# A change to a kernel

A Trainium2 kernel in Tile. Each change is traced through the code before it is run; then its result is given, and at the end why.

## The inputs

From the reference program:

~~~python
D_MODEL = 1024
BATCH = 1
SEQ = 256
DEPTH = 2
CHUNK = 64
Q_BLOCK = 128
MEM_LEN = 256
A_HEADS = 8
A_HEAD_DIM = 64
A_LEFT_CHUNKS = 8
A_BAND = (A_LEFT_CHUNKS + 1) * CHUNK
A_REL_MIN = -(CHUNK - 1)
A_REL_MAX = 256
A_REL_SIZE = A_REL_MAX - A_REL_MIN + 1
B_HEADS = 8
B_Q_LORA = 384
B_KV_LORA = 256
B_NOPE = 64
B_ROPE = 32
B_V = 64
ROPE_BASE = 10000.0
C_HEADS = 8
C_HEAD_DIM = 64
N_BRANCHES = 3
BRANCH_WIDTH = 512
A_COLS = 3 * A_HEADS * A_HEAD_DIM
B_COLS = B_Q_LORA + B_KV_LORA + B_ROPE
C_COLS = 3 * C_HEADS * C_HEAD_DIM
GATE_COLS = N_BRANCHES * D_MODEL
IN_COLS = A_COLS + B_COLS + C_COLS + C_HEADS + GATE_COLS
XA_HEADS = 4
XA_HEAD_DIM = 128
FFN_HIDDEN = ((8 * D_MODEL // 3 + 255) // 256) * 256
LN_EPS = 1e-5
RMS_EPS = 1e-6
CTX_LEN = 256
GRID_W = 64
A_WIDTH = 512
A_GROUPS = 4
CHUNK_2 = 128
B_QK_DIM = 64
B_V_DIM = 2 * B_QK_DIM
B_WIDTH = B_HEADS * B_V_DIM
QK_COLS = 2 * B_HEADS * B_QK_DIM
ROPE_THETA = 10000.0
C_WIDTH = 512
CONV_W = 3
N_BRANCH = 3
A_U = 0
def setup_inputs(seed=0):
    out = dict(first_inputs(seed))
    for name, value in second_inputs(seed + 1).items():
        if name != "x":
            out[name + "_2"] = value
    return out
def setup_inputs(seed=0):
    import zlib
    import numpy as np
    out = dict(_drawn_inputs(seed))
    spreads = {}
    factors = {'b_gate': 8.0,
     'b_q_norm': 8.0,
     'b_kv_norm': 8.0,
     'norm1_g_2': 4.497,
     'norm2_g_2': 18.791,
     'sgu_ln_g_2': 49.944,
     'sgu_b_2': 49.648,
     'q_norm_g_2': 29.551,
     'k_norm_g_2': 34.774,
     'lam_q1_2': 3.299,
     'lam_k1_2': 200.0,
     'lam_q2_2': 6.346,
     'lam_k2_2': 200.0,
     'subln_g_2': 200.0,
     'ffn_conv_b_2': 20.447}
    for name, (base, spread) in spreads.items():
        noise = np.random.default_rng([zlib.crc32(name.encode()), seed]).standard_normal(out[name].shape)
        drawn = base * np.exp(spread * noise) if base else spread * noise
        out[name] = __import__('jax').numpy.asarray(drawn.astype(out[name].dtype))
    for name, factor in factors.items():
        out[name] = (out[name] * factor).astype(out[name].dtype)
    return out
~~~

## The kernel

This version passes the check below. Parts that the changes do not touch are left out, as marked.

~~~python
import math
from contextlib import ExitStack
import concourse.bass as bass
import concourse.tile as tile
from concourse import mybir
from concourse._compat import with_exitstack
F32 = mybir.dt.float32
F32R = mybir.dt.float32r
I32 = mybir.dt.int32
AF = mybir.ActivationFunctionType
ALU = mybir.AluOpType
AX = mybir.AxisListType
PSUM = bass.MemoryType.PSUM
DRAM = bass.MemoryType.DRAM
L = 2
D = 1024
S = 256
FF1 = 2816
FF2 = 2816
NEG = -1e30
ALPHA = (2 * L) ** 0.25
@with_exitstack
def body(ctx: ExitStack, tc: tile.TileContext, A: dict, out: bass.AP):
    nc = tc.nc
    V = nc.vector
    SC = nc.scalar
    PE = nc.tensor
    GP = nc.gpsimd
    cst = ctx.enter_context(tc.tile_pool(name="cst", bufs=1))
    xp = ctx.enter_context(tc.tile_pool(name="xp", bufs=1))
    sm = ctx.enter_context(tc.tile_pool(name="sm", bufs=1))
    dp = ctx.enter_context(tc.tile_pool(name="dp", bufs=1, space=DRAM))
    SP = 4
    SP2 = 4
    cfg = {"narrow": True, "pt": 3, "rate": 0, "due": 0}
    fence = {}
    wp = ctx.enter_context(tc.tile_pool(name="wp", bufs=1))
    xc = ctx.enter_context(tc.tile_pool(name="xc", bufs=1))
    pp = ctx.enter_context(tc.tile_pool(name="pp", bufs=1, space=PSUM))
    BANKS = {"g": 4, "m": 2}
    def bank(tag):
        return pp.tile([128, 512], F32, name="acc_" + tag, tag=tag, bufs=BANKS[tag])
    def bank_pair():
        t = pp.tile([128, 1024], F32, name="acc_s", tag="s", bufs=1)
        return [t[:, 0:512], t[:, 512:1024]]
    def small(n=8, tag="sm"):
        if tag == "sq":
            return sm.tile([128, 8], F32, name="sq", tag="sq", bufs=4)
        if tag == "sa":
            return sm.tile([128, 8], F32, name="sa", tag="sa", bufs=24)
        if n > 8:
            return sm.tile([128, 16], F32, name="sm16", tag="sm16", bufs=8)
        return sm.tile([128, 8], F32, name="sm", tag="sm", bufs=32)
    def bank_g():
        return bank("g")
    def bank_m():
        return bank("m")
    def v3(ap, n):
        return ap.rearrange("p (a b) -> p a b", b=n)
    def behind(eng, ins):
        if eng in fence:
            tc.add_manual_dep(ins.ins, fence[eng].ins.name,
                              mybir.DependencyInfo(mybir.DependencyClass.NoSync, mybir.DependencyReason.DATA),
                              reason="conversions behind the norms")
    def wload(kt, n, srcs):
        raw = wp.tile([128, 1024], F32, name="raw", tag="raw", bufs=3)
        r3 = v3(raw[:, :kt * n], n)
        for c0, ap in srcs:
            w = ap.shape[1]
            cfg["load"] = nc.sync.dma_start(out=r3[:, :, c0:c0 + w], in_=ap.rearrange("(k p) n -> p k n", p=128))
        hi = wp.tile([128, 1024], F32R, name="whi", tag="whi", bufs=4)
        lo = wp.tile([128, 1024], F32R, name="wlo", tag="wlo", bufs=4)
        behind("A", SC.copy(hi[:, :kt * n], raw[:, :kt * n]))
        behind("D", V.tensor_sub(lo[:, :kt * n], raw[:, :kt * n], hi[:, :kt * n]))
        cfg["due"] += cfg["rate"]
        if cfg["due"] >= 1:
            cfg["due"] -= 1
            next(cfg["gen"], None)
        return v3(hi[:, :kt * n], n), v3(lo[:, :kt * n], n)
    def mm3(acc, sh, sl, mh, ml, first, last):
        PE.matmul(acc, sh, mh, start=first, stop=False)
        PE.matmul(acc, sh, ml, start=False, stop=False)
        PE.matmul(acc, sl, mh, start=False, stop=last)
    def gemm_N(xT, tbs, W, c0, n, emit, kt=8, extra=None, tail=0, ahead=None):
        accs = {}
        kper = min(2, kt)
        w0 = n if extra is None else n - extra.shape[1]
        def load(k):
            kn = min(kper, kt - k)
            rows = slice(k * 128, (k + kn) * 128)
            srcs = [(0, W[rows, c0:c0 + w0])]
            if extra is not None:
                srcs.append((w0, extra[rows, :]))
            return k, kn, wload(kn, n, srcs)
        def mult(tile_, tb):
            k, kn, (wh, wl) = tile_
            if tb not in accs:
                accs[tb] = bank("g")
            s = slice(tb * 128, tb * 128 + 128)
            for j in range(kn):
                kk = k + j
                mm3(accs[tb][:, :n], xT[0][:, kk, s], xT[1][:, kk, s], wh[:, j, :], wl[:, j, :], kk == 0, kk == kt - 1)
        ks = list(range(0, kt, kper))
        tail = min(tail, len(ks))
        for k in ks[:len(ks) - tail]:
            t = load(k)
            if k == 0 and ahead is not None:
                ahead()
            for tb in tbs:
                mult(t, tb)
        held = [load(k) for k in ks[len(ks) - tail:]]
        for tb in tbs:
            for t in held:
                mult(t, tb)
            emit(tb, accs[tb][:, :n])
    def gemm_T(xT, ntok, W, c0, ncb, kt=8, halves=0, major=0):
        per = 2 if kt == 4 else 1
        nb = 512 // ntok
        acc = None
        for cb in range(ncb):
            if ntok == 256 and kt == 8 and cfg["narrow"]:
                if cb % 2 == 0:
                    ws = [wload(4, 256, [(0, W[k * 128:(k + 4) * 128, c0 + cb * 128:c0 + cb * 128 + 256])]) for k in (0, 4)]
                blocks = [(ws[kk // 4][0][:, kk % 4, o:o + 128], ws[kk // 4][1][:, kk % 4, o:o + 128])
                          for o in (128 * (cb % 2),) for kk in range(8)]
            else:
                if cb % per == 0:
                    wh, wl = wload(kt, 128 * per, [(0, W[0:kt * 128, c0 + cb * 128:c0 + (cb + per) * 128])])
                o = 128 * (cb % per)
                blocks = [(wh[:, kk, o:o + 128], wl[:, kk, o:o + 128]) for kk in range(kt)]
            if cb % nb == 0:
                acc = v3(bank_g(), ntok)
            j = cb % nb
            cuts = [slice(0, ntok)] if cb >= halves else [slice(ntok // 2, ntok), slice(0, ntok // 2)]
            for cut in cuts:
                steps = [(i, kk) for kk in range(kt) for i in range(3)]
                if cb < major:
                    steps.sort()
                for n, (i, kk) in enumerate(steps):
                    wi, xi = ((0, 0), (0, 1), (1, 0))[i]
                    PE.matmul(acc[:, j, cut], blocks[kk][wi], xT[xi][:, kk, cut], start=n == 0, stop=n == len(steps) - 1)
            if j == nb - 1:
                yield cb - j, nb, acc
    def rsqrt(src, n, mul, eps, tag="sm"):
        v = small(tag=tag)[:, :n]
        V.tensor_scalar(out=v, in0=src, scalar1=mul, scalar2=eps, op0=ALU.mult, op1=ALU.add)
        return rsqrt_of(v, n, tag)
# ... lines 148 to 170 left out
    def split(dst, ps, scale=None):
        hi, lo = dst
        if scale is None:
            SC.copy(hi, ps)
            cfg["split"] = V.tensor_sub(lo, ps, hi)
        elif isinstance(scale, float):
            SC.activation(out=hi, in_=ps, func=AF.Copy, scale=scale)
            V.scalar_tensor_tensor(out=lo, in0=ps, scalar=scale, in1=hi, op0=ALU.mult, op1=ALU.subtract)
        else:
            SC.mul(hi, ps, scale)
            V.scalar_tensor_tensor(out=lo, in0=ps, scalar=scale, in1=hi, op0=ALU.mult, op1=ALU.subtract)
    def bcast_load(t, row):
        nc.sync.dma_start(out=t, in_=row.to_broadcast([128, row.shape[1]]))
    ident = cst.tile([128, 128], F32, name="ident")
    pick = cst.tile([128, 129], F32R, name="pick")
    cond = cst.tile([128, 8, 2], F32, name="cond")
    def to_T(nat, dst, tb, ks=(0, 4), tag="m"):
        pair_ = bank_pair() if tag == "m" and len(ks) == 2 and tb % 2 == 0 else None
        for k in ks:
            ps = bank(tag) if pair_ is None else pair_[k // 4]
            p3 = v3(ps, 128)
            for j in range(4):
                PE.transpose(p3[:, j, :], nat[:, (k + j) * 128:(k + j + 1) * 128], ident)
            s = slice(tb * 128, tb * 128 + 128)
            split((dst[0][:, k:k + 4, s], dst[1][:, k:k + 4, s]), p3)
    def columns(P, name, parts, dst=None):
        n = sum(ap.shape[0] for ap in parts)
        t = P.tile([n, 128], F32, name=name + "r", tag=name + "r")
# ... lines 199 to 204 left out
        if dst is None:
            dst = P.tile([128, n], F32, name=name, tag=name)
        SC.copy(dst, tp[:, 0:n])
        return dst
    def rows128(ap):
        return ap.rearrange("(c p) -> c p", p=128)
    def xt_tile():
        return xp.tile([128, 2, 8, 256], F32R, name="xT", tag="xT", bufs=2)
    def pair(t):
        return t[:, 0], t[:, 1]
    p1 = ExitStack()
    xo = p1.enter_context(tc.tile_pool(name="p1", bufs=1))
    def x_tile():
        return xp.tile([128, 1024], F32, name="x", tag="x", bufs=2)
    def kv_tile():
        return xo.tile([128, 1024], F32, name="kv", tag="kv", bufs=8)
    x = [x_tile() for _ in range(2)]
    xT = xt_tile()
    def load_x(k):
        for tb in range(2):
            cs = slice(k * 128, k * 128 + 512)
            nc.sync.dma_start(out=x[tb][:, cs], in_=A["x"][0, tb * 128:(tb + 1) * 128, cs])
        for tb in range(2):
            to_T(x[tb], pair(xT), tb, ks=(k,))
    nc.sync.dma_start(out=ident, in_=A["c_ident"])
    load_x(0)
    tri = xo.tile([128, 128], F32, name="tri")
    cmask = xo.tile([128, 128], F32, name="cmask")
    ones = xo.tile([128, 128], F32, name="ones")
    bcos = xo.tile([128, 2, 16], F32, name="bcos")
    bsin = xo.tile([128, 2, 16], F32, name="bsin")
    def constants():
# ... lines 237 to 239 left out
        posi = xo.tile([128, 2], I32, name="posi")
        nc.sync.dma_start(out=posi, in_=A["positions"].rearrange("o (b p) -> p (o b)", p=128))
        invf = xo.tile([128, 16], F32, name="invf")
        bcast_load(invf, A["c_invf"])
        halfpi = xo.tile([128, 1], F32, name="halfpi")
# ... lines 245 to 247 left out
        ang = xo.tile([128, 32], F32, name="ang")
        kk_ = xo.tile([128, 32], F32, name="kk")
        for tb in range(2):
            V.tensor_scalar(out=v3(ang, 16)[:, tb, :], in0=invf, scalar1=posf[:, tb:tb + 1], scalar2=None, op0=ALU.mult)
        MAGIC = 12582912.0
# ... lines 253 to 283 left out
    def transpose_bank(P, s2d, n=4, bufs=None):
        ps = bank_m()
        p3 = v3(ps, 128)
        for j in range(n):
            PE.transpose(p3[:, j, :], s2d[:, j * 128:(j + 1) * 128], ident)
        pt = P.tile([128, 512], F32, name="pt", tag="pt", bufs=bufs or cfg["pt"])
        SC.copy(pt[:, :n * 128], ps[:, :n * 128])
        return v3(pt, 128)
    def branch_attention(P, score, pv, scale, bias, msk, y):
        late = []
        for qb, hs in ((0, range(8)), (1, range(4)), (1, range(4, 8))):
# ... lines 295 to 302 left out
            for e in range(2):
                s = P.tile([128, 512], F32, name="sp", tag="sp", bufs=SP)
# ... lines 305 to 308 left out
            def finish(qb=qb, hs=hs, hsets=hsets, nh=nh, sps=sps):
                pts = [transpose_bank(P, s) for s in sps]
                ops = v3(bank_m()[:, :nh * 128], 128)
                nkt = qb + 1
                for i in range(nh):
                    for kt in range(nkt):
                        for e in (1, 0):
                            PE.matmul(ops[64 * e:64 * e + 64, i, :], pv(hsets[e][i], kt), pts[e][:, i * nkt + kt, :],
                                      start=kt == 0, stop=kt == nkt - 1)
                p0 = hs[0] // 2
                qs = slice(qb * 128, qb * 128 + 128)
                split((y[0][:, p0:p0 + nh, qs], y[1][:, p0:p0 + nh, qs]), ops)
            late.append(finish)
            if len(late) > 1:
                late.pop(0)()
        late.pop()()
    def evac_T(dst, gen):
        for i, (cb, nb, ps) in enumerate(gen):
            V.tensor_copy(dst[:, cb:cb + nb, :], ps)
    def layer_norm(tb, r, st, gt, bt):
        mv = small()[:, :2]
        V.bn_aggr(out=mv, in_=st)
        rstd = rsqrt(mv[:, 1:2], 1, 1.0, 1e-5)
        for hh in range(2):
            cs = slice(hh * 512, (hh + 1) * 512)
            V.scalar_tensor_tensor(out=r[:, cs], in0=r[:, cs], scalar=mv[:, 0:1], in1=gt[:, cs],
                                   op0=ALU.subtract, op1=ALU.mult)
            cfg["ln"] = V.scalar_tensor_tensor(out=r[:, cs], in0=r[:, cs], scalar=rstd, in1=bt[:, cs],
                                               op0=ALU.mult, op1=ALU.add)
    def post_norm(P, lhs, W, kt, x, gname, bname, l, want_T=True, filler=None, tile_=None, mid=None):
        gt, bt = [tile_() if tile_ else P.tile([128, 1024], F32, name="ln", tag="ln", bufs=2) for _ in range(2)]
        bcast_load(gt, A[gname][l:l + 1, :])
        bcast_load(bt, A[bname][l:l + 1, :])
        st = [small(12)[:, :12].rearrange("p (a b) -> p a b", b=6) for _ in range(2)]
        emits = []
        for c in range(2):
            def emit(tb, ps, c=c):
                cs = slice(c * 512, (c + 1) * 512)
                V.scalar_tensor_tensor(out=x[tb][:, cs], in0=x[tb][:, cs], scalar=ALPHA, in1=ps,
                                       op0=ALU.mult, op1=ALU.add)
                V.bn_stats(out=st[tb][:, c, :], in_=x[tb][:, cs])
            if kt > 4:
                gemm_N(lhs, (0, 1), W, c * 512, 512, emit, kt=kt, tail=4 if c else 0)
            else:
                emits.append(emit)
            if mid is not None and c == 0:
                mid()
        if kt == 4:
            ws = [[wload(2, 512, [(0, W[k * 128:(k + 2) * 128, c * 512:c * 512 + 512])]) for k in (0, 2)] for c in range(2)]
            for tb in range(2):
                s = slice(tb * 128, tb * 128 + 128)
                for c in range(2):
                    acc = bank_g()
                    for k in range(4):
                        wh, wl = ws[c][k // 2]
                        mm3(acc, lhs[0][:, k, s], lhs[1][:, k, s], wh[:, k % 2, :], wl[:, k % 2, :], k == 0, k == 3)
                    emits[c](tb, acc)
        fence.pop("D", None)
        for tb in range(2):
            layer_norm(tb, x[tb], st[tb], gt, bt)
        if want_T and gname == "ln_xa_g":
            fence["D"] = cfg["ln"]
        if filler is not None:
            filler()
        xTn = xt_tile() if want_T else None
        if want_T:
            for tb in range(2):
                to_T(x[tb], pair(xTn), tb)
        return x, xTn
    def mixer(l, xT):
        W = A["w_in"][l]
        with tc.tile_pool(name="mix", bufs=1, reuse_waits="tile") as P:
            xTp = pair(xT)
            def y_tile():
                return P.tile([128, 2, 4, 256], F32R, name="y", tag="y", bufs=2)
            def nat_v(c0, ahead=None, tail=0):
                v = kv_tile()
                vv = v3(v, 512)
                def emit(tb, ps):
                    SC.copy(vv[:, tb, :], ps)
                gemm_N(xTp, (0, 1), W, c0, 512, emit, ahead=ahead, tail=tail)
                return vv
            def qk_T(c0):
                q = v3(kv_tile(), 256)
                evac_T(q, gemm_T(xTp, 256, W, c0, 4))
                return q
# ... lines 395 to 397 left out
            ed = P.tile([128, 8, 384], F32, name="bias", tag="bias", bufs=1)
# ... lines 399 to 406 left out
            def sc64(q, k):
                def f(ps, h, qb, nk):
                    r = slice(64 * (h % 2), 64 * (h % 2) + 64)
                    PE.matmul(ps, q[r, h // 2, qb * 128:qb * 128 + 128], k[r, h // 2, 0:nk], start=True, stop=True)
                return f
            def pv64(v):
                return lambda h, kt: v[:, kt, h * 64:h * 64 + 64]
# ... lines 414 to 419 left out
            bfg = P.tile([128, 8], F32, name="bfg", tag="bfg")
# ... lines 421 to 429 left out
            kr = P.tile([128, 2, 32], F32, name="kr", tag="kr")
            lf = P.tile([128, 2, 8], F32, name="lf", tag="lf")
            def lat_emit(n, dst, g):
                def emit(tb, ps):
                    t = P.tile([128, 512], F32, name="g", tag="g", bufs=2)
                    ss = small()[:, :1]
                    SC.activation(out=t[:, :n], in_=ps[:, :n], func=AF.Square, accum_out=ss)
                    if n == 256:
                        SC.copy(kr[:, tb, :], ps[:, 256:288])
                        V.tensor_tensor(out=lf[:, tb, :], in0=ps[:, 288:296], in1=bfg, op=ALU.add)
                    rs = rsqrt(ss, 1, 1.0 / n, 1e-6)
                    SC.mul(t[:, :n], ps[:, :n], rs)
                    pst = v3(bank_m(), 128)
                    for j in range(n // 128):
                        PE.transpose(pst[:, j, :], t[:, j * 128:(j + 1) * 128], ident)
                    for j in range(n // 128):
                        s = slice(tb * 128, tb * 128 + 128)
                        split((dst[0][:, j, s], dst[1][:, j, s]), pst[:, j, :], scale=g[:, j:j + 1])
# ... lines 448 to 465 left out
            nF = P.tile([8, 256], F32, name="nF", tag="nF")
            V.tensor_scalar(out=nF, in0=psF[0:8, 0:256], scalar1=-1.0, scalar2=None, op0=ALU.mult)
            fd = dp.tile([8, 256], F32, name=f"fd{l}")
            nc.sync.dma_start(out=fd, in_=nF)
            bc = P.tile([128, 8, 384], F32, name="bias", tag="bias", bufs=1)
# ... lines 471 to 476 left out
            def rope32(dst, src, tb, nh):
                t = P.tile([128, 64], F32, name="rt", tag="rt", bufs=4)
                t3 = v3(t[:, :nh * 16], 16)
                u = P.tile([128, 64], F32, name="rt", tag="rt", bufs=4)
# ... lines 481 to 490 left out
            kpe = P.tile([128, 2, 32], F32, name="kpe", tag="kpe")
# ... lines 492 to 496 left out
            def heads_T(dst, nat, tb):
                ps = bank_m()
                p3 = v3(ps, 128)
                for j in range(4):
                    PE.transpose(p3[0:96, j, :], nat[:, j * 96:(j + 1) * 96], ident)
                SC.copy(dst[0:96, :, tb * 128:tb * 128 + 128], p3[0:96])
            for hg in range(2):
                def emit_kv(tb, ps, hg=hg):
                    p4 = v3(ps, 128)
                    V.tensor_copy(v3(vb[:, tb, hg * 256:hg * 256 + 256], 64), p4[:, :, 64:128])
                    t = P.tile([128, 512], F32, name="sp", tag="sp", bufs=SP)
                    t3 = v3(t[:, :384], 96)
                    SC.copy(t3[:, :, 0:64], p4[:, :, 0:64])
                    SC.copy(t3[:, :, 64:96], kpe[:, tb:tb + 1, :].to_broadcast([128, 4, 32]))
                    heads_T(bk[hg], t, tb)
                def emit_q(tb, ps, hg=hg):
                    p4 = v3(ps, 96)
                    t = P.tile([128, 512], F32, name="sp", tag="sp", bufs=SP)
                    t3 = v3(t[:, :384], 96)
                    SC.copy(t3[:, :, 0:64], p4[:, :, 0:64])
                    rope32(t3[:, :, 64:96], p4[:, :, 64:96], tb, 4)
                    heads_T(bq[hg], t, tb)
                gemm_N(ckvT, (0, 1), A["b_w_ukv"][l], hg * 512, 512, emit_kv, kt=2)
                gemm_N(cqT, (0, 1), A["b_w_uq"][l], hg * 384, 384, emit_q, kt=3)
            def sc96(ps, h, qb, nk):
                PE.matmul(ps, bq[h // 4][0:96, h % 4, qb * 128:qb * 128 + 128], bk[h // 4][0:96, h % 4, 0:nk],
                          start=True, stop=True)
            yb = y_tile()
            branch_attention(P, sc96, pv64(vb), 96 ** -0.5, None, True, pair(yb))
            mT = P.tile([128, 8, 256], F32, name="mT", tag="mT")
            def merge(n, y, fin):
                proj = gemm_T(y, 256, A["w_branch"][l, n], 0, 8, kt=4)
                gate = gemm_T(xTp, 256, W, 3752 + n * 1024, 8)
                for (cb, nb, gps), (_, _, pps) in zip(gate, proj):
                    g = P.tile([128, 2, 256], F32, name="g", tag="g", bufs=2)
# ... lines 532 to 550 left out
    memx = xo.tile([128, 2, 8, 256], F32R, name="memT")
    memT = pair(memx)
    def mem_T():
        for tb in range(2):
            t = kv_tile()
            nc.sync.dma_start(out=t, in_=A["mem"][0, tb * 128:(tb + 1) * 128, :])
            to_T(t, memT, tb, tag="g")
    def mem_k(l):
        kx = v3(kv_tile(), 256)
        evac_T(kx, gemm_T(memT, 256, A["xa_w_kv"][l], 0, 4))
        return kx
    def mem_v(l):
        vx = v3(kv_tile(), 512)
        def emit(tb, ps):
            SC.copy(vx[:, tb, :], ps)
        gemm_N(memT, (0, 1), A["xa_w_kv"][l], 512, 512, emit)
        return vx
    modd = dp.tile([L, 2, 6144], F32, name="modd")
    scT = xo.tile([128, 8, 32], F32, name="scT")
    def ada_prep():
        V.memset(scT, 0.0)
        cc = xo.tile([16, 128], F32, name="cc")
# ... lines 573 to 582 left out
        zo = xo.tile([128, 129], F32, name="zo")
# ... lines 584 to 586 left out
    ab = xo.tile([128, 512], F32, name="ab", tag="ab")
    part = dp.tile([2, 2048], F32, name="part")
    def ada_half(h, raw_tile):
        g0 = 2048 * (h // 2)
        k0 = 4 * (h % 2)
        acc = bank_m()
        for k in range(k0, k0 + 4):
            for hf in range(2):
                raw = raw_tile()
                behind("S", nc.sync.dma_start(out=raw, in_=A["ada_w_2"][0, k * 128:(k + 1) * 128, g0 + hf * 1024:g0 + hf * 1024 + 1024]))
                for jj in range(2):
                    j = hf * 2 + jj
                    PE.matmul(acc[32 * j:32 * j + 32, :], scT[:, k, :], raw[:, jj * 512:(jj + 1) * 512],
                              start=k == k0, stop=k == k0 + 3)
        cols = [slice(g0 + j * 512, g0 + j * 512 + 512) for j in range(4)]
        if k0 == 0:
            for j in range(4):
# ... lines 604 to 610 left out
    def ada_first(units):
        for c0, k0 in units:
            acc = [kv_tile() for _ in range(2)]
            for s_ in range(2):
                V.memset(acc[s_], 0.0)
                src = A["ada_b_2"][0:1, c0:c0 + 1024] if k0 == 0 else part[s_:s_ + 1, c0 - 2048:c0 - 1024]
                nc.sync.dma_start(out=acc[s_][0:1, :], in_=src)
            for k in range(k0, 8):
                raw = wp.tile([128, 1024], F32, name="raw", tag="raw", bufs=3)
                nc.sync.dma_start(out=raw, in_=A["ada_w_2"][0, k * 128:(k + 1) * 128, c0:c0 + 1024])
                for s_ in range(2):
                    V.scalar_tensor_tensor(out=acc[s_], in0=raw, scalar=cond[:, k, s_:s_ + 1], in1=acc[s_],
                                           op0=ALU.mult, op1=ALU.add)
                if k < 7:
                    yield
            hl = []
            for s_ in range(2):
                hi = wp.tile([128, 1024], F32R, name="whi", tag="whi", bufs=4)
                lo = wp.tile([128, 1024], F32R, name="wlo", tag="wlo", bufs=4)
                SC.copy(hi, acc[s_])
                V.tensor_sub(lo, acc[s_], hi)
                hl.append((hi, lo))
            for j in range(2):
                cs = slice(j * 512, j * 512 + 512)
                ps = bank_m()
                for s_ in range(2):
                    for i in range(2):
                        PE.matmul(ps, pick[:, 1 - s_:129 - s_], hl[s_][i][:, cs], start=s_ + i == 0, stop=s_ + i == 2)
                SC.copy(acc[0][0:2, cs], ps[0:2, :])
            nc.sync.dma_start(out=modd[0, :, c0:c0 + 1024], in_=acc[0][0:2, :])
            yield
    ADA_UNITS = [[(4096, 0), (5120, 0)], [(2048, 4), (3072, 4)]]
    def ada_last():
        W = A["ada_w_2"][1]
        bias = A["ada_b_2"][1:2]
        for c0 in (0, 512, 1024, 1536, 2048, 3072, 4096, 5120):
            both = c0 < 2048
            acc = cfg["acc"]()
            V.memset(acc, 0.0)
            for j in range(2):
                c = c0 if both else c0 + 512 * j
                nc.sync.dma_start(out=acc[0:1, j, :], in_=bias[:, c:c + 512])
            for k in range(0, 8, 2 if both else 1):
                raw = wp.tile([128, 1024], F32, name="raw", tag="raw", bufs=3)
                if both:
                    nc.sync.dma_start(out=v3(raw, 512), in_=W[k * 128:(k + 2) * 128, c0:c0 + 512].rearrange("(k p) n -> p k n", p=128))
                    for kk in range(2):
                        for s in range(2):
# ... lines 659 to 666 left out
            hi = v3(wp.tile([128, 1024], F32R, name="whi", tag="whi", bufs=4), 512)
            lo = v3(wp.tile([128, 1024], F32R, name="wlo", tag="wlo", bufs=4), 512)
# ... lines 669 to 679 left out
    def wide_xT():
        return tuple(xp.tile([128, 8, 512], F32R, name="xT", tag="xT", bufs=2) for _ in range(2))
    def squares(tb, c, junk):
        if c == 0:
            ssq[tb] = small(tag="sq")[:, :2]
        cs = slice(c * 512, (c + 1) * 512)
        ins = SC.activation(out=junk, in_=xs[tb][:, cs], func=AF.Square, accum_out=ssq[tb][:, c:c + 1])
        if c == 0:
            V.tensor_scalar(out=ssq[tb][:, 0:1], in0=ssq[tb][:, 0:1], scalar1=1e-6 * D, scalar2=None, op0=ALU.add)
        else:
            fence["A"] = ins
    def mod_row(get, l, s, i):
        t = get()
        bcast_load(t, modd[l, s:s + 1, i * 1024:(i + 1) * 1024])
        return t
    def mod_rows(get, l, streams, gname, i0):
        g = get()
        bcast_load(g, A[gname][l:l + 1, :])
        rows = {}
        for s in streams:
            sh = mod_row(get, l, s, i0)
            sc = mod_row(get, l, s, i0 + 1)
            V.scalar_tensor_tensor(out=sc, in0=sc, scalar=1.0, in1=g, op0=ALU.add, op1=ALU.mult)
            rows[s] = sh, sc
        return rows
    def modulate(get, tb, sh, sc):
        h = get()
        halves = [slice(hh * 512, (hh + 1) * 512) for hh in range(2)]
        for cs in halves:
            V.tensor_tensor(out=h[:, cs], in0=xs[tb][:, cs], in1=sc[:, cs], op=ALU.mult)
        v = small()[:, :1]
        V.tensor_scalar(out=v, in0=ssq[tb][:, 0:1], scalar1=ssq[tb][:, 1:2], scalar2=1.0 / D, op0=ALU.add, op1=ALU.mult)
        rs = rsqrt_of(v, 1)
        fence["D"] = cfg["rsqrt"]
        for cs in halves:
            V.scalar_tensor_tensor(out=h[:, cs], in0=h[:, cs], scalar=rs, in1=sh[:, cs], op0=ALU.mult, op1=ALU.add)
        return h
    mem = {}
    for l in range(L):
        mfin = mixer(l, xT)
        with tc.tile_pool(name="xa", bufs=1, reuse_waits="tile") as P:
            def adar_tile():
                return P.tile([128, 1024], F32, name="adar", tag="adar", bufs=8)
            def fill_k(n):
                mem[n] = mem_k(n)
# ... lines 725 to 728 left out
            def emit_qx(tb, ps):
                t = P.tile([128, 512], F32, name="sp", tag="sp", bufs=SP)
                SC.copy(t, ps)
                pst = v3(bank_m(), 128)
                for j in range(4):
                    PE.transpose(pst[:, j, :], t[:, j * 128:(j + 1) * 128], ident)
                V.tensor_copy(qx[:, :, tb * 128:tb * 128 + 128], pst)
            gemm_N(pair(xT), (0, 1), A["xa_w_q"][l], 0, 512, emit_qx, tail=4)
            pts = {}
            for qb in range(2):
                xps = bank_pair()
                for hp in range(2):
                    ps = v3(xps[hp], 256)
                    for i in range(2):
                        PE.matmul(ps[:, i, :], qx[:, 2 * hp + i, qb * 128:qb * 128 + 128], kx[:, 2 * hp + i, :],
                                  start=True, stop=True)
                    s = P.tile([128, 512], F32, name="sp", tag="sp", bufs=SP)
                    softmax_bank(v3(s, 256), ps, [0, 1], 256, 128 ** -0.5)
# ... lines 747 to 749 left out
            for qb in range(2):
                ops = v3(bank_m(), 128)
                for h in range(4):
                    for kt in range(2):
                        PE.matmul(ops[:, h, :], vx[:, kt, h * 128:h * 128 + 128],
                                  pts[qb, h // 2][:, (h % 2) * 2 + kt, :], start=kt == 0, stop=kt == 1)
                qs = slice(qb * 128, qb * 128 + 128)
                split((oT[:, 0, 0:4, qs], oT[:, 1, 0:4, qs]), ops)
            x, xT = post_norm(P, pair(oT), A["xa_w_o"][l], 4, x, "ln_xa_g", "ln_xa_b", l,
                              filler=lambda: ada_half(0 if l == 0 else 2, adar_tile))
        with tc.tile_pool(name="ffn", bufs=1, reuse_waits="tile") as P:
            hT = P.tile([128, 2, 22, 256], F32R, name="hT", tag="hT")
            Wgu = A["ffn_w_gu"][l]
            def gates():
                t = [P.tile([128, 512], F32, name="gn", tag="gn", bufs=2) for _ in range(2)]
                def emit(tb, ps):
                    SC.copy(t[tb], ps)
                gemm_N(pair(xT), (0, 1), Wgu, 0, 512, emit, tail=4)
                for cb in (0, 2):
                    acc = v3(bank_g(), 256)
                    for j in range(2):
                        for tb in range(2):
                            PE.transpose(acc[:, j, tb * 128:tb * 128 + 128], t[tb][:, (cb + j) * 128:(cb + j) * 128 + 128], ident)
                    yield cb, 2, acc
                for cb, nb, ps in gemm_T(pair(xT), 256, Wgu, 512, 18):
                    yield cb + 4, nb, ps
            gg = gates()
            uu = gemm_T(pair(xT), 256, Wgu, FF1, 22)
            for (cb, nb, gps), (_, _, ups) in zip(gg, uu):
                sg = P.tile([128, 2, 256], F32, name="sg", tag="sg", bufs=2)
                SC.activation(out=sg, in_=gps, func=AF.Silu)
                V.tensor_tensor(out=sg, in0=sg, in1=ups, op=ALU.mult)
                split((hT[:, 0, cb:cb + nb, :], hT[:, 1, cb:cb + nb, :]), sg)
                if cb == 0:
                    cfg.update(gen=ada_first(ADA_UNITS[l]), rate=0.3 if l == 0 else 0.16)
            last = l == L - 1
            if last:
                for tb in range(2):
                    t = xc.tile([128, 1024], F32, name="xc", tag="xc", bufs=2)
                    nc.sync.dma_start(out=t, in_=A["ctx_2"][0, tb * 128:(tb + 1) * 128, :])
                    x.append(t)
                xs = x
                hT2 = wide_xT()
                rows = mod_rows(kv_tile, 0, (1, 0), "norm1_g_2", 0)
                def sg_tile():
                    return P.tile([128, 512], F32, name="sg", tag="sg", bufs=2)
                def ctx_T():
                    for tb in (2, 3):
                        for c in range(2):
                            squares(tb, c, sg_tile())
                    fence.clear()
                    for tb in (2, 3):
                        to_T(modulate(kv_tile, tb, *rows[1]), hT2, tb)
            def halfway():
                cfg["rate"] = 0
                for _ in cfg["gen"]:
                    pass
                if last:
                    ctx_T()
                else:
                    fence["S"] = cfg["load"]
            def xc_tile():
                return xc.tile([128, 1024], F32, name="xc", tag="xc", bufs=2)
# ... lines 813 to 823 left out
    cfg.update(narrow=False, pt=2)
    ad = ExitStack()
    PD = ad.enter_context(tc.tile_pool(name="ad", bufs=1))
    cfg["gen"] = ada_last()
    cfg["acc"] = lambda: PD.tile([128, 2, 512], F32, name="ada", tag="ada", bufs=1)
    def md_tile(P):
        return lambda: P.tile([128, 1024], F32, name="md", tag="md", bufs=7)
    def modulated(P, l, streams, gname, i0):
        hT = wide_xT()
        rows = mod_rows(md_tile(P), l, streams, gname, i0)
        for s in streams:
            for tb in (2 * s, 2 * s + 1):
                h = modulate(lambda: P.tile([128, 1024], F32, name="ht", tag="ht", bufs=2), tb, *rows[s])
                to_T(h, hT, tb)
                if s == streams[-1]:
                    fence["D"] = cfg["split"]
        return hT
    def residual(P, l, streams, i, lhs, W, kt, norm=True, final=False):
        tbs = [tb for s in streams for tb in (2 * s, 2 * s + 1)]
        gr = {s: mod_row(md_tile(P), l, s, i) for s in streams}
        for c in range(2):
            cs = slice(c * 512, (c + 1) * 512)
            def emit(tb, ps, c=c, cs=cs):
                t = P.tile([128, 512], F32, name="rs", tag="rs", bufs=2)
                V.tensor_tensor(out=t, in0=gr[tb // 2][:, cs], in1=ps, op=ALU.mult)
                V.tensor_tensor(out=xs[tb][:, cs], in0=xs[tb][:, cs], in1=t, op=ALU.add)
                if norm:
                    squares(tb, c, t)
                if final:
                    nc.sync.dma_start(out=out[0, tb * 128:(tb + 1) * 128, cs], in_=xs[tb][:, cs])
            gemm_N(lhs, tbs, W, c * 512, 512, emit, kt=kt, tail=4 if c else 0)
    GC = math.sqrt(2.0 / math.pi)
    for l in range(L):
# ... lines 857 to 861 left out
        W = A["w_in_2"][l]
        hT = hT2
        with tc.tile_pool(name="mix2", bufs=1, reuse_waits="tile") as P:
            def sp_tile():
                return P.tile([128, 516], F32, name="sp", tag="sp", bufs=SP2)
            wsT = P.tile([128, 4, 128], F32, name="wsT", tag="wsT")
            nc.sync.dma_start(out=wsT, in_=A["sgu_wT"][l].rearrange("g q p -> q g p"))
            bsb = P.tile([128, 4, 128], F32, name="bsb", tag="bsb")
# ... lines 870 to 873 left out
            subs = P.tile([128, 1], F32, name="subs", tag="subs")
# ... lines 875 to 883 left out
            nlam = P.tile([128, 1], F32, name="nlam", tag="nlam")
            V.tensor_tensor(out=nlam, in0=le[:, 1:2], in1=le[:, 0:1], op=ALU.subtract)
            V.tensor_scalar(out=nlam, in0=nlam, scalar1=lam_init, scalar2=None, op0=ALU.subtract)
            osc = P.tile([128, 3], F32, name="osc", tag="osc")
# ... lines 888 to 894 left out
            gains = P.tile([128, 2, 64], F32, name="gains", tag="gains")
            tabs = P.tile([128, 2, 2, 2, 64], F32, name="tabs", tag="tabs")
# ... lines 897 to 910 left out
            PA = att.enter_context(tc.tile_pool(name="att", bufs=1, reuse_waits="tile"))
            Vt = PA.tile([128, 4, 1024], F32, name="Vt", tag="Vt")
            rq = {}
            qk = {}
            def qk_emit(which, hg, held):
                def emit(tb, ps):
                    i = 4 * (1 - which) + tb
                    c = qk[hg][:, i * 512:i * 512 + 512]
                    held[tb] = c
                    c8 = v3(c, 64)
                    sq = sp_tile()[:, :512]
                    ss = small()[:, :8]
                    ca = c.rearrange("p (h a d) -> p a h d", a=2, d=64)
                    SC.copy(ca, ps.rearrange("p (a h d) -> p a h d", a=2, d=64))
                    SC.activation(out=sq, in_=ps, func=AF.Square)
                    V.tensor_reduce(out=ss, in_=v3(sq, 64), axis=AX.X, op=ALU.add)
                    rs = rsqrt(ss, 8, 1.0 / 64, 1e-6)
                    if which == 0:
                        V.tensor_scalar(out=rq[tb][:, :, 4 * hg:4 * hg + 4], in0=rs.rearrange("p (a h) -> p a h", a=2),
                                        scalar1=0.125, scalar2=None, op0=ALU.mult)
                    else:
                        for a_ in range(2):
                            V.tensor_tensor(out=ca[:, a_], in0=ca[:, a_], op=ALU.mult,
                                            in1=rs[:, 4 * a_:4 * a_ + 4].unsqueeze(2).to_broadcast([128, 4, 64]))
                    if tb < 2:
                        t2 = sp_tile()[:, :512]
                        u5 = t2.rearrange("p (m h f) -> p m h f", h=2, f=16)
                        s5 = c.rearrange("p (m h f) -> p m h f", h=2, f=16)
                        T2 = tabs[:, which, 1, tb, :].rearrange("p (g h f) -> p g h f", g=2, h=2)
                        for hf in range(2):
                            V.tensor_tensor(out=u5[:, :, hf, :].rearrange("p (m g) f -> p m g f", g=2),
                                            in0=s5[:, :, 1 - hf, :].rearrange("p (m g) f -> p m g f", g=2),
                                            in1=T2[:, :, hf, :].unsqueeze(1).to_broadcast([128, 8, 2, 16]), op=ALU.mult)
                        V.tensor_tensor(out=c8, in0=c8,
                                        in1=tabs[:, which, 0, tb:tb + 1, :].to_broadcast([128, 8, 64]), op=ALU.mult)
                        V.tensor_tensor(out=c, in0=c, in1=t2, op=ALU.add)
                    else:
                        V.tensor_tensor(out=c8, in0=c8, in1=gains[:, which:which + 1, :].to_broadcast([128, 8, 64]),
                                        op=ALU.mult)
                return emit
            def qk_gemm(which, hg, c0, tbs, tail=2):
                held = {}
                gemm_N(hT, tbs, W, c0 + hg * 256, 512, qk_emit(which, hg, held),
                       extra=W[:, c0 + 512 + hg * 256:c0 + 512 + hg * 256 + 256], tail=tail)
                return held
            order = (2, 3, 0, 1)
            O = P.tile([128, 2 * ns, 8, 128], F32, name="O", tag="O")
            for tb in qtbs:
                rq[tb] = P.tile([128, 2, 8], F32, name="rq", tag="rq", bufs=4)
            def k_gemm(hg, tail=2):
                if ns == 2:
                    qk[hg] = P.tile([128, 4096], F32, name="qk", tag=("mT", "y")[hg], bufs=1)
                else:
                    qk[hg] = P.tile([128, 3072], F32, name="qk", tag="qk", bufs=2)
                return qk_gemm(1, hg, 2048, order, tail)
            def q_gemm(hg):
                return qk_gemm(0, hg, 1024, qtbs)
            def head_T(k, q, h):
                res = []
                for held, nm, t in zip((k, q), ("KT", "QT"), bank_pair()):
                    n = len(held)
                    for tb in range(n):
                        PE.transpose(t[:, tb * 128:tb * 128 + 128], held[tb][:, h * 128:h * 128 + 128], ident)
                    d = PA.tile([128, 2, n * 128], F32R, name=nm, tag=nm, bufs=2)
                    split((d[:, 0], d[:, 1]), t[:, 0:n * 128])
                    res.append(d)
                return res
            def v_gemm(hg):
                def emit(tb, ps):
                    SC.copy(Vt[:, tb, hg * 512:hg * 512 + 512], ps)
                gemm_N(hT, order, W, 3072 + hg * 512, 512, emit, tail=2)
            def attend(h, KT, QT, ahead=None):
                o3 = v3(bank_m(), 128)
                nxt = None
                for tb in qtbs:
# ... lines 986 to 1001 left out
                    p = [PA.tile([128, 512], F32, name="ap", tag="ap", bufs=4)[:, :nk] for _ in range(2)]
# ... lines 1003 to 1017 left out
            def head_norm(tb):
                ss = small(tag="sa")[:, :8]
                for hh in range(2):
                    sq = PA.tile([128, 512], F32, name="ap", tag="ap", bufs=4)
# ... lines 1022 to 1045 left out
            def gelu2(ps):
                x_ = sp_tile()[:, :512]
                t_ = sp_tile()[:, :512]
                SC.copy(x_, ps)
                SC.activation(out=t_, in_=ps, func=AF.Square)
                V.scalar_tensor_tensor(out=t_, in0=t_, scalar=1 / 0.044715, in1=x_, op0=ALU.add, op1=ALU.mult)
                SC.activation(out=t_, in_=t_, func=AF.Tanh, scale=GC * 0.044715)
                V.scalar_tensor_tensor(out=x_, in0=t_, scalar=1.0, in1=x_, op0=ALU.add, op1=ALU.mult)
                return x_
            def flat(ps):
                return ps.rearrange("p a b -> p (a b)")
            def y_tile():
                return P.tile([128, 2, 4, ntok], F32R, name="y", tag="y", bufs=3 - ns)
            def gating(PB):
                sv = PB.tile([128, 2 * ns, 512], F32, name="sv", tag="sv")
                def emit_sv(tb, ps):
                    gv = gelu2(ps)
                    st = small()[:, :6]
                    mv = small()[:, :2]
                    V.bn_stats(out=st, in_=gv)
                    V.bn_aggr(out=mv, in_=st)
                    rs = rsqrt(mv[:, 1:2], 1, 1.0, 4e-6)
                    V.tensor_scalar(out=sv[:, tb, :], in0=gv, scalar1=mv[:, 0:1], scalar2=rs, op0=ALU.subtract, op1=ALU.mult)
# ... lines 1069 to 1086 left out
            def merge(n, y, Wb, kt):
                proj = gemm_T(y, ntok, Wb, 0, 8, kt=kt)
                gate = gemm_T(hT, ntok, W, 5632 + n * 1024, 8)
                for (cb, nb, gps), (_, _, pps) in zip(gate, proj):
                    g = sp_tile()[:, :512]
                    SC.activation(out=g, in_=flat(gps), func=AF.Tanh, scale=0.5)
                    m = flat(mT[:, cb:cb + nb, :])
                    if n == 2:
                        V.scalar_tensor_tensor(out=m, in0=g, scalar=1.0, in1=flat(pps), op0=ALU.add, op1=ALU.mult)
                    else:
                        V.scalar_tensor_tensor(out=g, in0=g, scalar=1.0, in1=flat(pps), op0=ALU.add, op1=ALU.mult)
                        V.tensor_tensor(out=m, in0=m, in1=g, op=ALU.add)
# ... lines 1099 to 1110 left out
                        def w_(t):
                            return cw[:, t * 4 + cb + j:t * 4 + cb + j + 1]
# ... lines 1113 to 1119 left out
            mT = P.tile([128, 8, ntok], F32, name="mT", tag="mT", bufs=1)
# ... lines 1121 to 1127 left out
            with tc.tile_pool(name="yb", bufs=1, reuse_waits="tile") as PB:
                yb = PB.tile([128, 2, 8, ntok], F32R, name="yb", tag="yb")
# ... lines 1130 to 1144 left out
        with tc.tile_pool(name="ffn2", bufs=1, reuse_waits="tile") as P:
            fcw = P.tile([128, 3, 44], F32, name="fcw", tag="fcw")
# ... lines 1147 to 1152 left out
            def conv(ps, cb, nb):
                u = P.tile([128, 512], F32, name="u", tag="u", bufs=4)
# ... lines 1155 to 1167 left out
            for npart in ((12, 10) if ns == 2 else (22,)):
                hid = P.tile([128, 2, 12 if ns == 2 else 22, ntok], F32R, name="hid", tag="hid")
# ... lines 1170 to 1193 left out
_INS = [
# ... lines 1195 to 1201 left out
_OUTS = [((1, 256, 1024), "float32")]
# ... lines 1203 to 1215 left out
def _arrays(inputs):
    import numpy as np
    d = {n: np.ascontiguousarray(inputs[n]) for n in _INS}
    rb = np.asarray(inputs["a_rel_bias"])
    d["rb"] = np.ascontiguousarray(np.pad(rb, ((0, 0), (0, 0), (64, 0))))
    d["sgu_wT"] = np.ascontiguousarray(np.swapaxes(np.asarray(inputs["sgu_w_2"]), 2, 3))
    d.update({k: np.ascontiguousarray(v) for k, v in _constants().items()})
    return d
def kernel(**inputs):
# ... lines 1225 to 1231 left out
    for name, a in _arrays(inputs).items():
        arrays[f"in_{name}_dram"] = a
        args[name] = nc.dram_tensor(f"in_{name}_dram", a.shape, _mybir.dt.from_np(a.dtype), kind="ExternalInput").ap()
    shape, dtype = _OUTS[0]
    o = nc.dram_tensor("out_0_dram", shape, _mybir.dt.from_np(_np.dtype(dtype)), kind="ExternalOutput").ap()
# ... lines 1237 to 1241 left out
~~~

## The check

Each version is built for the chip and then run in the instruction-level simulator with its race detector on. The run must end, and the outputs must be finite and agree with the reference within bounds. A version can fail by a data race, a semaphore race, a deadlock, NaN or inf, wrong values, a read of memory that it has not written, or a refusal by the build. The simulator fills memory that was never written with NaN and refuses most reads of bytes that still belong to an earlier tile. Tile gives a tile its slot at its first write; tiles of one tag take their slots in the order in which the code first writes them, while other ready work may be reordered; a deadlock over slots is found when the kernel is built. The race detector takes semaphore waits and drains, with what follows from them, as order. Queue order serves between TensorE's matmuls and transposes, except in the row-tile case below; on another engine it does not order a compute instruction's write after an earlier compute instruction's read, whatever the distance. It also counts as data races, when nothing orders them, two engines on one PSUM bank and 32-partition quadrant, reads included; two matmuls from different row tiles of one tiling mode into one bank and quadrant; and two Pool instructions in which different Q7 cores both read or both write the same 16 partitions, the cores being counted from each operand's start partition. A wait on an engine's compute instruction covers its earlier compute instructions. Most reads of SBUF or PSUM bytes last written under another tensor's name are refused, padding included.

## Change 1, to the kernel above

~~~diff
--- before.py
+++ after.py
@@ -62,6 +62,9 @@
             tc.add_manual_dep(ins.ins, fence[eng].ins.name,
                               mybir.DependencyInfo(mybir.DependencyClass.NoSync, mybir.DependencyReason.DATA),
                               reason="conversions behind the norms")
+    def after(ins, other):
+        tc.add_manual_dep(ins.ins, other.ins.name,
+                          mybir.DependencyInfo(mybir.DependencyClass.NoSync, mybir.DependencyReason.DATA), reason="order")
     def wload(kt, n, srcs):
         raw = wp.tile([128, 1024], F32, name="raw", tag="raw", bufs=3)
         r3 = v3(raw[:, :kt * n], n)
@@ -81,7 +84,7 @@
         PE.matmul(acc, sh, mh, start=first, stop=False)
         PE.matmul(acc, sh, ml, start=False, stop=False)
         PE.matmul(acc, sl, mh, start=False, stop=last)
-    def gemm_N(xT, tbs, W, c0, n, emit, kt=8, extra=None, tail=0, ahead=None):
+    def gemm_N(xT, tbs, W, c0, n, emit, kt=8, extra=None, tail=0, ahead=None, late=False):
         accs = {}
         kper = min(2, kt)
         w0 = n if extra is None else n - extra.shape[1]
@@ -110,8 +113,16 @@
                 mult(t, tb)
         held = [load(k) for k in ks[len(ks) - tail:]]
         for tb in tbs:
-            for t in held:
-                mult(t, tb)
+            if late:
+                assert tail == len(ks)
+                accs[tb] = bank("g")
+                s = slice(tb * 128, tb * 128 + 128)
+                steps = [(p, k + j, w[p // 2][:, j, :]) for p in range(3) for k, kn, w in held for j in range(kn)]
+                for i, (p, kk, w) in enumerate(steps):
+                    PE.matmul(accs[tb][:, :n], xT[p % 2][:, kk, s], w, start=i == 0, stop=i == len(steps) - 1)
+            else:
+                for t in held:
+                    mult(t, tb)
             emit(tb, accs[tb][:, :n])
     def gemm_T(xT, ntok, W, c0, ncb, kt=8, halves=0, major=0):
         per = 2 if kt == 4 else 1
@@ -340,29 +351,15 @@
         bcast_load(gt, A[gname][l:l + 1, :])
         bcast_load(bt, A[bname][l:l + 1, :])
         st = [small(12)[:, :12].rearrange("p (a b) -> p a b", b=6) for _ in range(2)]
-        emits = []
         for c in range(2):
             def emit(tb, ps, c=c):
                 cs = slice(c * 512, (c + 1) * 512)
                 V.scalar_tensor_tensor(out=x[tb][:, cs], in0=x[tb][:, cs], scalar=ALPHA, in1=ps,
                                        op0=ALU.mult, op1=ALU.add)
                 V.bn_stats(out=st[tb][:, c, :], in_=x[tb][:, cs])
-            if kt > 4:
-                gemm_N(lhs, (0, 1), W, c * 512, 512, emit, kt=kt, tail=4 if c else 0)
-            else:
-                emits.append(emit)
+            gemm_N(lhs, (0, 1), W, c * 512, 512, emit, kt=kt, tail=min(4, kt // 2) if c else 0)
             if mid is not None and c == 0:
                 mid()
-        if kt == 4:
-            ws = [[wload(2, 512, [(0, W[k * 128:(k + 2) * 128, c * 512:c * 512 + 512])]) for k in (0, 2)] for c in range(2)]
-            for tb in range(2):
-                s = slice(tb * 128, tb * 128 + 128)
-                for c in range(2):
-                    acc = bank_g()
-                    for k in range(4):
-                        wh, wl = ws[c][k // 2]
-                        mm3(acc, lhs[0][:, k, s], lhs[1][:, k, s], wh[:, k % 2, :], wl[:, k % 2, :], k == 0, k == 3)
-                    emits[c](tb, acc)
         fence.pop("D", None)
         for tb in range(2):
             layer_norm(tb, x[tb], st[tb], gt, bt)
@@ -616,8 +613,9 @@
                 src = A["ada_b_2"][0:1, c0:c0 + 1024] if k0 == 0 else part[s_:s_ + 1, c0 - 2048:c0 - 1024]
                 nc.sync.dma_start(out=acc[s_][0:1, :], in_=src)
             for k in range(k0, 8):
-                raw = wp.tile([128, 1024], F32, name="raw", tag="raw", bufs=3)
-                nc.sync.dma_start(out=raw, in_=A["ada_w_2"][0, k * 128:(k + 1) * 128, c0:c0 + 1024])
+                raw = kv_tile()
+                ld = nc.sync.dma_start(out=raw, in_=A["ada_w_2"][0, k * 128:(k + 1) * 128, c0:c0 + 1024])
+                after(ld, cfg["load"])
                 for s_ in range(2):
                     V.scalar_tensor_tensor(out=acc[s_], in0=raw, scalar=cond[:, k, s_:s_ + 1], in1=acc[s_],
                                            op0=ALU.mult, op1=ALU.add)
@@ -630,6 +628,7 @@
                 SC.copy(hi, acc[s_])
                 V.tensor_sub(lo, acc[s_], hi)
                 hl.append((hi, lo))
+            yield
             for j in range(2):
                 cs = slice(j * 512, j * 512 + 512)
                 ps = bank_m()
@@ -764,7 +763,7 @@
                 t = [P.tile([128, 512], F32, name="gn", tag="gn", bufs=2) for _ in range(2)]
                 def emit(tb, ps):
                     SC.copy(t[tb], ps)
-                gemm_N(pair(xT), (0, 1), Wgu, 0, 512, emit, tail=4)
+                gemm_N(pair(xT), (0, 1), Wgu, 0, 512, emit, tail=4, late=True)
                 for cb in (0, 2):
                     acc = v3(bank_g(), 256)
                     for j in range(2):
@@ -781,7 +780,7 @@
                 V.tensor_tensor(out=sg, in0=sg, in1=ups, op=ALU.mult)
                 split((hT[:, 0, cb:cb + nb, :], hT[:, 1, cb:cb + nb, :]), sg)
                 if cb == 0:
-                    cfg.update(gen=ada_first(ADA_UNITS[l]), rate=0.3 if l == 0 else 0.16)
+                    cfg.update(gen=ada_first(ADA_UNITS[l]), rate=0.34 if l == 0 else 0.2)
             last = l == L - 1
             if last:
                 for tb in range(2):
~~~

### Trace

**1. Diff by hunk.**
- `after`: a NoSync edge from one instruction to another.
- `gemm_N(late=...)`: when set, one "g" bank per `tb`, and 24 matmuls sorted by product instead of by k.
- `post_norm`: the kt == 4 block goes, and `gemm_N` runs for both column halves with tail 0, then `min(4, kt // 2)`. Tags raw/whi/wlo and banks "g".
- `ada_first`: `raw` moves from tag "raw" (pool wp, 3 slots) to `kv_tile()` (tag "kv", 8 slots). Its DMA gets an edge to `cfg["load"]`.
- `ada_first`: a new `yield` between the hi/lo split and the matmuls.
- `gates`: `late=True`.
- Rates 0.3/0.16 become 0.34/0.2.

**2. Late order.** kt=8 and kper=2 give ks = 0,2,4,6, so tail=4 equals len(ks) and the assert holds. p=0 uses xT[0] with w[0], p=1 uses xT[1] with w[0], p=2 uses xT[0] with w[1]. That is hi·hi, lo·hi, hi·lo, the same three products as `mm3`. start is set only at i=0 and stop at i=23. `w` is bound inside the comprehension before the later loop rebinds it. Four held loads need 4 whi and 4 wlo, and each tag has 4. The first loop is empty, so no bank is allocated twice. This closes.

**3. post_norm at kt=4.** c=0: ks=(0,2), tail 0, n=512, so each load fills [128, 2·512] = 1024 floats. Both tbs take a bank; `kk == 0` starts and `kk == 3` stops. c=1: tail=2, two held loads. Four banks are used in total, tag "g" has 4. `bn_stats` writes st[tb][:, c, :] for both c before `layer_norm`. For kt=22, min(4, 11)=4 as before. No wait was written in the removed block; Tile derives them from the tiles. Closed.

**4. Does the new yield overfill whi/wlo?** `hl` holds 2 whi and 2 wlo across some wloads. `gemm_T` at 256 tokens holds two loads (`for k in (0, 4)`), consumed before its yield to the caller. 2 + 2 = 4, whether the split comes inside the first or the second load of a pair. In post_norm c=0 with tail 0, one load is live beside `hl`. The held tail of 4 comes after `mid`, where `cfg["rate"] = 0` and the generator is drained. It fits exactly.

**5. The NoSync edge.** `cfg["load"]` is the latest wload DMA, earlier in the program and on the same SP queue, so the edge points backwards. It is set before any `ada_first` step, since those run inside wload or `halfway`. No cycle comes from the edge alone.

**6. kv tiles, layer 0.** ada_first holds acc ×2, plus one raw at a time. Two memory tiles for layer 1 might be live, and two norm rows if post_norm takes them from kv. That is at most 7 of 8 from what can be named.

**7. kv tiles, layer 1: how far is the generator when other kv tiles appear?** `ADA_UNITS[1]` has two units with k0=4. Nexts per unit: k=4, 5, 6, then k=7 with the split, then the matmuls: 5, so 10 in all. After cb == 0 the loop still runs 9 pairs of `gates` (18 wloads) and 10 pairs of `uu` (20). 38 · 0.2 = 7.6, so 7 nexts. Five finish unit one; the sixth writes acc ×2 and reads k=4, the seventh k=5. Two k steps remain with both acc tiles live.

**8. What comes next in kv.** `rows = mod_rows(kv_tile, 0, (1, 0), ...)` writes g, sh1, sc1, sh0, sc0. g dies after the second multiply. sh1/sc1 live until `ctx_T`, which runs after the drain in `halfway`. rows[0] belongs to tb 0 and 1, whose x is not final before post_norm ends; its use is in lines left out. Live: 4 rows + 2 acc = 6. One raw makes 7, which fits.

**9. Where do gt and bt of the FFN post_norm live?** The call is left out (lines 813 to 823). The choices are `tile_()` or tag "ln" in P.
- Bytes per partition: hT 45056, gn 4096, sg 4096, wp 45056, x 8192, xT 32768, kv 32768, memT 16384, xc 8192. Sum 196608.
- Visible small tiles: sm 2432; ident, pick and cond about 1.1 KB; tri, cmask and ones 1536; ab 2048; scT 1024; cc, zo, bcos, bsin, ang and kk about 1.5 KB. Near 9.7 KB.
- Total about 206.3 KB in thousands of bytes. Tag "ln" would add 8192, giving about 214500 against 212992 (the Trainium skill's SBUF page gives about 208 KiB usable). It does not fit.
- `xc` has 2 slots, both held at l=1 by the ctx tiles appended to `x`.
- So on the printed names kv is the place left for gt and bt at l=1, though the line itself is unseen.

**10. Count with gt and bt in kv.** Before the change: 4 rows + gt + bt + 2 acc = 8, exactly the 8 slots, with raw in wp. After it: post_norm c=0 makes 11 wloads, 0.6 + 2.2 = 2.8, so the eighth next asks for raw of k=6 as a ninth live tile.

**11. Can reordered work free a slot?**
- acc needs this raw.
- gt/bt need `layer_norm`, which needs the c=1 product. Its whi tiles come after the `hl` tiles of the same tag, and those wait on acc.
- sh1/sc1 need `modulate`, whose h is a later kv tile.
- rows[0] needs the normed x.

Every release sits behind the stuck raw, so the wait is a cycle found at build time.

**12. Other places.** The kv raw is written whole by its DMA before the two STT reads, F32 in SBUF, legal. `acc[0]` is overwritten from `ps` only after both splits. Values are unchanged except for summation order.

**13. Weighing.** The GEMM reorderings and the new yield close. The move of `raw` into "kv" takes layer 1 to nine live tiles on eight slots, provided the unseen call draws its norm rows from kv, which the space sum and the full `xc` point to. If those rows lie elsewhere, nothing else found would fail. The forecast is a slot deadlock at build.

Verdict before the run: it deadlocks (chance of passing: 36 in 100).

### Result

The version deadlocked.

~~~text
DeadlockException: Deadlock detected!
Tile kv_11197 (needed by I-11198, InstDMACopy from kernel.py::617) is waiting for a slot of tag 'kv' (without tag= or offset=, a tile's tag is its name) of pool 'p1' (bufs=8); all of that tag's slots are held by kv_10718, kv_10719, kv_11119, kv_11121, kv_11124, kv_11126, kv_11129, kv_11130.
Tile raw_11275 (needed by I-11276, InstDMACopy from kernel.py::73) is waiting for a slot of tag 'raw' (without tag= or offset=, a tile's tag is its name) of pool 'wp' (bufs=3); all of that tag's slots are held by raw_11221, raw_11239, raw_11257.
If the tiles on a line above must be live at the same time, raise bufs= for their tag or give some of them another tag.
  line 1236, in kernel: with _tile.TileContext(nc) as tc:
~~~

## Trying a fix

Steps 7 to 11 found it: `kv_11197`, the line 617 `raw`, is ninth; the holders are acc `kv_10718` and `kv_10719`, four rows, and likely gt and bt (`kv_11129`, `kv_11130`). Both units need 10 nexts, but 38 · 0.2 gives 7. A higher rate ends them before `mod_rows`.

~~~diff
--- before.py
+++ after.py
@@ -781,5 +781,5 @@
                 split((hT[:, 0, cb:cb + nb, :], hT[:, 1, cb:cb + nb, :]), sg)
                 if cb == 0:
-                    cfg.update(gen=ada_first(ADA_UNITS[l]), rate=0.34 if l == 0 else 0.2)
+                    cfg.update(gen=ada_first(ADA_UNITS[l]), rate=0.34 if l == 0 else 0.28)
             last = l == L - 1
             if last:
~~~

At 0.28 the 38 wloads left in the gate and up products give 10.64, so the tenth next, which writes `modd`, falls before `mod_rows`. Rows, gt and bt then meet no acc or raw tile. The new risk is the second unit's split inside `gemm_T`: two `hl` tiles and two loads still make four of whi and wlo. Left-out lines of the FFN call, which could take more kv tiles, are the remaining doubt. Chance of passing: 84 in 100.

The patched version passed the check.

The run confirms that ending both units before `mod_rows` clears the deadlock; the patched version was not run on a chip. The cause's "38 · 0.2 gives 7" omits the 0.66 left in `due` by layer 0: 8 nexts are made. The patch cures the fault, giving up the slower spread into `post_norm`. A drain before `mod_rows` would not depend on the rate. The call that gives gt and bt their tiles is among the left-out lines, so their use of kv is inferred.

## Why change 1 failed

The deciding rule is Tile's, as the check states it: a tile takes its slot at its first write, and tiles of one tag are first written in code order, so each live tile needs a slot of its own. In the kernel before the change the same eight kv tiles could be live, but `raw` came from tag "raw" in `wp`, so no ninth claim fell on kv.

On a chip. The build stops while the instructions are being ordered, so no program exists and nothing reaches a chip.

The trace in hindsight. Steps 7 to 11 reached the real cause. Their progress count is off.

Step 7's "so 7 nexts" and "Two k steps remain" omit `due` carried from layer 0. There 49 · 0.34 = 16.66 leaves 0.66, and 0.66 + 7.6 = 8.26 gives 8 nexts, with one k step left.

Step 10's "the eighth next asks for raw of k=6" is therefore false: it is the ninth, for k=7, at the fourth wload of `post_norm`. The ids agree: 11197 + 4 + 8 split ids + 12 matmuls = 11221.

Step 9 inferred the left-out call from space; kv_11129 and kv_11130 fit it. In the patched version 0.66 + 38 · 0.28 = 11.3 covers all 10 nexts inside the loop.

To carry over. When a generator's temporary moves into a tag shared with long-lived tiles, count that tag's live tiles at each point where the generator may be suspended, carrying its rate counter over from the earlier layer.
